# A change to a kernel

A Trainium2 kernel in raw Bass. Each change is traced through the code before it is run; then its result is given, and at the end why.

## The inputs

From the reference program:

~~~python
D_MODEL = 1024
BATCH = 1
SEQ = 512
DEPTH = 2
GRID_W = 64
CTX_LEN = 256
HEAD_DIM = 64
D_CONV = 512
CONV_K = 31
NA_HEADS = 8
NA_MAX_ROWS = 8
NA_COLS = 16
WA_HEADS = 8
WA_KV_HEADS = 2
WA_WINDOW = 128
WA_BLOCK = 128
ROPE_BASE = 10000.0
EPS = 1e-6
D_NA = NA_HEADS * HEAD_DIM
D_WA = WA_HEADS * HEAD_DIM
D_WA_KV = WA_KV_HEADS * HEAD_DIM
SPLIT_SIZES = (2 * D_CONV, D_CONV, D_NA, D_NA, D_NA, D_NA, D_WA, D_WA_KV, D_WA_KV, D_WA, 3 * D_MODEL)
D_IN = sum(SPLIT_SIZES)
SPLIT_POINTS = tuple(int(v) for v in np.cumsum(SPLIT_SIZES)[:-1])
SPLIT_STARTS = (0,) + SPLIT_POINTS
N_MIXERS = 2
LRU_WIDTH = 1280
LRU_BLOCKS = 10
LRU_BLOCK_W = LRU_WIDTH // LRU_BLOCKS
LRU_CONV = 4
LRU_C = 8.0
N_HEADS = 16
N_KV = 4
GROUP = N_HEADS // N_KV
N_BRANCH = 3
CMP_BLOCK = 32
CMP_STRIDE = 16
CMP_HIDDEN = 256
SEL_BLOCK = 64
N_SELECT = 8
WINDOW = 512
Q_BLOCK = 64
FORCED_BONUS = 1e4
NEG = -1e30
Q_COLS = N_HEADS * HEAD_DIM
KV_COLS = 2 * N_KV * HEAD_DIM
D_FF = 3072
FFN_CONV = 3
def setup_inputs(seed=0):
    out = dict(first_inputs(seed))
    for name, value in second_inputs(seed + 1).items():
        if name != "x":
            out[name + "_2"] = value
    return out
def setup_inputs(seed=0):
    import zlib
    import numpy as np
    out = dict(_drawn_inputs(seed))
    spreads = {}
    factors = {'norm_g': 8.0,
     'b_ada': 3.615,
     'conv_b': 8.0,
     'cln_g': 8.0,
     'cln_b': 8.0,
     'na_q_norm': 8.0,
     'na_k_norm': 8.0,
     'na_rpb': 8.0,
     'wa_q_norm': 8.0,
     'wa_k_norm': 8.0,
     'wa_sink': 8.0,
     'lru_gate_b_2': 180.096,
     'nsa_cmp_b1_2': 64.0,
     'ffn_conv_b_2': 30.648,
     'lru_norm_g_2': 64.0,
     'lru_conv_b_2': 64.0,
     'lru_gate_w_2': 47.424,
     'lru_a_param_2': 62.04,
     'nsa_norm_g_2': 8.0,
     'nsa_w_in_2': 3.337,
     'nsa_cmp_pos_2': 8.0,
     'nsa_cmp_w1_2': 5.437,
     'nsa_cmp_w2_2': 4.496,
     'nsa_w_out_2': 3.132,
     'ffn_norm_g_2': 8.0,
     'lru_w_in_2': 8.0,
     'lru_conv_w_2': 8.0,
     'lru_w_out_2': 8.0}
    for name, (base, spread) in spreads.items():
        noise = np.random.default_rng([zlib.crc32(name.encode()), seed]).standard_normal(out[name].shape)
        drawn = base * np.exp(spread * noise) if base else spread * noise
        out[name] = jnp.asarray(drawn.astype(out[name].dtype))
    for name, factor in factors.items():
        out[name] = (out[name] * factor).astype(out[name].dtype)
    return out
~~~

## The kernel

This version passes the check below. Parts that the changes do not touch are left out, as marked.

~~~python
import itertools
import math
from contextlib import ExitStack
import numpy as np
import concourse.bass as bass
from concourse import mybir
F32 = mybir.dt.float32
F32R = mybir.dt.float32r
ALU = mybir.AluOpType
ACT = mybir.ActivationFunctionType
AX = mybir.AxisListType
S = 512
# ... lines 13 to 17 left out
NRAW = 3
NSPL = 3
# ... lines 20 to 34 left out
SM_N = _n
# ... lines 36 to 49 left out
        self.count, self.latest, self.at, self.seen = {}, {}, {}, {}
# ... lines 51 to 57 left out
    def did(self, name, *keys, by=1):
        n = self.count[name] = self.count.get(name, 0) + by
        self.latest[name.split("_")[0]] = (name, n)
        for k in keys:
            self.at.setdefault(k, []).append((name, n))
        return self.sem(name), by
# ... lines 64 to 66 left out
    def due(self, who, *keys):
        need, seen = {}, self.seen.setdefault(who, {})
        for k in listed(keys):
            for name, n in (self.known[k] if self.known is not None else ()):
                if n > seen.get(name, 0):
                    need[name] = seen[name] = n
        return [(self.sem(name), n) for name, n in sorted(need.items())]
# ... lines 74 to 77 left out
        self.slot, self.after = {}, {}
    def take(self, name):
        i = self.idle.pop(0)
        self.slot[name], self.after[name] = i, self.free[i]
    def release(self, name, *keys):
        i = self.slot[name]
        assert i not in self.idle
        self.idle.append(i)
        self.free[i] = list(keys)
    def of(self, name):
        return self.slots[self.slot[name]]
# ... lines 89 to 98 left out
        self.banks, self.free, self.held, self.after = banks, free, {}, {}
    def take(self, name, which):
        self.held[name] = which
        self.after[name] = listed([self.free[i] for i in which])
        for i in which:
            self.free[i] = None
    def release(self, name, *keys):
        for i in self.held[name]:
            self.free[i] = list(keys)
    def of(self, name):
        return self.banks[self.held[name][0]]
class Inert:
    def then_inc(self, sem, by): return self
    def wait_ge(self, sem, n): return self
    def matmul(self, *a, **k): return self
    def transpose(self, *a, **k): return self
    def activation(self, *a, **k): return self
    def preload_act_table_set(self, *a): return self
    def tensor_copy(self, *a, **k): return self
    def tensor_tensor(self, *a, **k): return self
# ... lines 119 to 133 left out
R768 = [(0, 512, 0), (512, 256, 512)]
# ... lines 135 to 196 left out
class Plan:
    def __init__(self, PS, STAT, T, U):
        self.pairs, self.stat = Ring(PS), Ring(STAT)
        self.tmp = self.T_ring = Ring(T)
        self.W, self.wj, self.parts = [], {}, {}
        self.steps, self.sub = {}, {}
        self.orders, self.banks, self.pts = {}, {}, {}
        self.begin()
        for L in range(2):
            self.mix(L)
        self.tmp = Ring(U)
# ... lines 208 to 211 left out
    def chunk(self, name, part, args):
        self.wj[name, part] = len(self.W)
        self.W.append(args)
    def linear(self, name, parts):
        self.pairs.take(name)
        self.parts[name] = parts
        for i, (args, _) in enumerate(parts):
            self.chunk(name, i, args)
# ... lines 220 to 234 left out
    def rms(self, sq):
        for k in range(8):
            self.tmp.take(("h", sq, k))
            if k:
# ... lines 239 to 256 stand in the diff
        for i in range(6):
            self.pairs.take(("x", i))
            self.pairs.release(("x", i), ("x", i))
        self.pairs.take("roots0")
# ... lines 261 to 264 left out
    def border(self):
        self.win(("cb", 1, 0), 1, 512)
        self.win(("ca", 1, 0), 1, 0)
        for k in range(8):
            self.tick(3, k)
# ... lines 270 to 273 left out
    def win(self, name, L, col):
        self.linear(name, [((f"w_in{L}", col // 128, 0, 1024, 1), list(range(8)))])
    def mix(self, L):
# ... lines 277 to 282 left out
        for m in range(8):
            nm = ("wo", L, m)
            self.linear(nm, [((f"w_o{L}", m, 0, 1024, 1), list(range(8)))])
# ... lines 286 to 304 left out
    def branch(self, L, br):
# ... lines 306 to 380 left out
        for ph in range(5):
# ... lines 382 to 391 left out
            steps, at = [], {k: list(v) for k, v in late.items()}
            for kind, m, col in chunks:
                for k, v in chain(kind, m).items():
                    at.setdefault(len(steps) + k, []).extend(v)
                steps += lin(kind, m, col)
            n = len(steps)
# ... lines 398 to 407 left out
                    at.setdefault(1 if f else 18, []).extend(to)
            made, late = woven(steps, at, 0, n, heads(ph - 1))
            order += tapped(made, 3 if L == 0 else 5, ph > 0) + ([("gate", L, br, ph - 1, f) for f in range(2)] if ph else [])
        assert not late
# ... lines 412 to 420 stand in the diff
        def merge(m):
            return lin("mg", m, cm) + [("mgev", ("mg", L, br, m))]
        def proj(m):
            nm = ("pj", L, br, m)
# ... lines 425 to 437 left out
        for m in range(4):
            steps, at = lin("cg", m, 1024), (3, 5, 2, 2)[m]
            order += beside(steps[0:at] + conv[m] + steps[at:] + [("cgev", ("cg", L, br, m))])
# ... lines 441 to 447 left out
        return order + (tick(30) + tick(31) + [("modend", L, 2)] if L == 0 else [])
    def attn(self, L, br):
# ... lines 450 to 453 left out
        p2, p3 = lent.slots
        B = self.banks[L, br] = Banks([p2[:, 0:512], p2[:, 512:1024], p3[:, 0:512], p3[:, 512:1024]],
                                      [lent.free[0], lent.free[0], lent.free[1], lent.free[1]])
        pt = self.pts[L, br] = Ring([0, 1])
        turn, tmp, pairs = 0, self.tmp, self.pairs
        for u in order:
            kind, nm = u[0], u[1]
            if kind == "lin":
                if u[2] == 0:
                    woven = nm[0] in ("ak", "aq", "av", "ag") or nm[0] == "mg" and nm[3] < 3 + br
                    self.linear(nm, [((u[3], u[4], 0, 128 * u[5], POOLED if woven and L and br else 1), list(range(u[5])))])
# ... lines 465 to 620 left out
        self.bank, self.mbank = Ring(banks[0:5], free[0:5]), Ring(banks[5:8], free[5:8])
# ... lines 622 to 631 left out
        bank, tmp = self.bank, self.tmp
# ... lines 633 to 646 left out
        elif u[0] in ("vt", "gt"):
# ... lines 648 to 714 left out
        at = {(2, 4): [("const",)], (5, 3): [("gt", ("n", 20))], (5, 5): [("gl", 0)], (5, 7): [("gl", 1)], (6, 1): [("gl", 2)], (6, 3): [("gl", 3)],
              (12, 4): [("hid", 0)], (13, 0): [("c2", 0)], (13, 4): [("c2out", 0)], (16, 2): [("hid", 1)], (16, 6): [("c2", 1)], (17, 0): [("c2out", 1)]}
# ... lines 717 to 785 left out
def build(nc, t, out):
    ctx = ExitStack()
    def sb(name, shape, dt=F32, stack=ctx):
        return stack.enter_context(nc.sbuf_tensor(name, shape, dt))
    with ctx:
        X = sb("X", [128, 8, S])
        RAW = [sb(f"RAW{i}", [128, 1024]) for i in range(NRAW)]
        WH = [sb(f"WH{i}", [128, 1024], F32R) for i in range(NSPL)]
        WL = [sb(f"WL{i}", [128, 1024], F32R) for i in range(NSPL)]
        CO = sb("CO", [128, 512])
        MODS = [sb(f"MOD{i}", [128, 24, 2]) for i in range(2)]
        AB = sb("AB", [128, 8, 2])
        EPSC = sb("EPSC", [128, 1])
# ... lines 799 to 805 stand in the diff
        SMA = sb("SMA", [128, SM_1], F32, both)
        with ExitStack() as first:
            sb("gapx", [128, 16 * NT], F32, first)
            MW = [sb(f"MW{i}", [128, 512], F32, first) for i in range(NMOD)]
# ... lines 810 to 813 left out
        HH, HL, Y, CC, CSG, APD, CGH, CGL = ([None, None] for _ in range(8))
        OO, QA, QB, KA, KB, VV, QG, PT, AGH, AGL = ({} for _ in range(10))
        MKR, IDR, RC, ER, BS, BT = ([None, None] for _ in range(6))
        for L in range(2):
# ... lines 818 to 908 left out
        ident, ones, bones, rmat = (CO[:, 128 * i:128 * i + 128] for i in range(4))
        sems = ExitStack()
        E = Events(lambda name: sems.enter_context(nc.semaphore("s_" + name)))
        did, due, here = E.did, E.due, E.here
        P = Plan([PS[:, i, :] for i in range(4)], [STAT[:, i, :] for i in range(8)], T, U)
        pairs, stat = P.pairs, P.stat
        def smc(a, b):
            return SMA[:, a:b] if a < SM_1 else SM[:, a - SM_1:b - SM_1]
        def sm(name, a=0, n=None):
            o, w = SM_AT[name]
            return smc(o + a, o + a + (w - a if n is None else n))
        def xa(k, a0, n):
            return X[:, k, a0:a0 + n] if a0 < S else XC2[:, k, a0 - S:a0 - S + n]
        def buf(name):
            return (P.T_ring if name in P.T_ring.slot else P.tmp).of(name)
        def was(name):
            return (P.T_ring if name in P.T_ring.slot else P.tmp).after[name]
# ... lines 926 to 928 left out
        half = {j: i % NSPL for i, j in enumerate(rounded)}
        earlier = {j: ("wfree", rounded[i - NSPL]) if i >= NSPL else None for i, j in enumerate(rounded)}
        def sp_loads(sp, upto):
            while done["sync"] <= min(upto, len(P.W) - 1):
# ... lines 933 to 936 left out
                sp.dma_start(RAW[j % NRAW][:, 0:n], t[name][i, :, c0:c0 + n]).then_inc(*did(f"q_w{j % NRAW}", ("raw", j), by=16))
                done["sync"] += 1
        def act_split(act, upto):
            while done["act"] <= min(upto, len(P.W) - 1):
                j = done["act"]
                n, how = P.W[j][3:5]
                if how and how != POOLED:
                    for w in due("act", ("raw", j), earlier[j]):
                        act.wait_ge(*w)
                    act.activation(WH[half[j]][:, 0:n], RAW[j % NRAW][:, 0:n], ACT.Copy).then_inc(*did("act_whi", ("whi", j)))
                done["act"] += 1
        def dve_split(dve, upto):
            while done["dve"] <= min(upto, len(P.W) - 1):
                j = done["dve"]
                n, how = P.W[j][3:5]
                if how == 1:
                    for w in due("dve", ("whi", j)):
                        dve.wait_ge(*w)
                    dve.tensor_tensor(WL[half[j]][:, 0:n], RAW[j % NRAW][:, 0:n], WH[half[j]][:, 0:n].bitcast(F32), ALU.subtract).then_inc(*did("dve_wlo", ("wlo", j)))
                done["dve"] += 1
        def pool_split(pool, its):
            for j in its:
                n = P.W[j][3]
                for w in due("pool", ("whi", j)):
                    pool.wait_ge(*w)
                done["turn"] += 1
                pool.tensor_tensor(WL[half[j]][:, 0:n], RAW[j % NRAW][:, 0:n], WH[half[j]][:, 0:n].bitcast(F32), ALU.subtract).then_inc(*did("pool_wlo", ("wlo", j), ("turn", done["turn"])))
        def pool_weights(pool, upto):
            while done["pool"] <= min(upto, len(P.W) - 1):
                j = done["pool"]
                n, how = P.W[j][3:5]
                if how == POOLED:
                    for w in due("pool", ("raw", j), earlier[j], ("turn", done["turn"])):
                        pool.wait_ge(*w)
                    pool.tensor_copy(WH[half[j]][:, 0:n], RAW[j % NRAW][:, 0:n]).then_inc(*did("pool_whi", ("whi", j)))
                    pool_split(pool, [j])
                done["pool"] += 1
        def ahead(name, part=0):
            return P.wj[name, part] + NSPL - 1
        def pe_linear(pe, name, rhs, ranges, need, among=None):
# ... lines 977 to 979 left out
            for part, (_, ks) in enumerate(parts):
# ... lines 981 to 995 left out
                mm.then_inc(*did("pe_lin", ("wfree", j), ("lin", name) if part == len(parts) - 1 else ("linpart", name, part)))
# ... lines 997 to 1050 left out
        def dve_rms(dve, sq, hh, hl, need, scale_of, bias_of, split=None):
# ... lines 1052 to 1054 left out
            def low(k):
                h = buf(("h", sq, k))
                for q, (a0, n, c) in enumerate(ranges):
# ... lines 1058 to 1060 left out
                    if bi is None:
                        dve.tensor_tensor(lo, h[:, a0:a0 + n], hi, ALU.subtract).then_inc(*did("dve_h", ("hl", sq, k)))
                    else:
                        dve.scalar_tensor_tensor(lo, h[:, a0:a0 + n], bi, hi, ALU.add, ALU.subtract).then_inc(*did("dve_h", ("hl", sq, k)))
# ... lines 1065 to 1077 left out
        def act_rms(act, sq, hh, bias_of, split=None):
            for k in range(8):
# ... lines 1080 to 1082 left out
                for q, (a0, n, c) in enumerate(R768 if sq == "in" else R512):
                    for w in due("act", ("hx", sq, k, q), ("sh0", k // 2) if sq == "in" else None):
                        act.wait_ge(*w)
                    if bias_of(k, q) is None:
                        act.activation(hh[:, k, a0:a0 + n], h[:, a0:a0 + n], ACT.Copy).then_inc(*did("act_h", ("hh", sq, k, q)))
# ... lines 1088 to 1128 left out
        def dve_context_low(dve, k):
            for w in due("dve", ("hhc", k)):
                dve.wait_ge(*w)
            dve.scalar_tensor_tensor(HL[1][:, k, S:NT], context(k), MODS[1][:, k, 1:2], HH[1][:, k, S:NT].bitcast(F32), ALU.add, ALU.subtract).then_inc(*did("dve_h", ("hlc", k)))
# ... lines 1133 to 1148 left out
        def sp_begin(sp):
            sp.dma_start(SMA[:, :], t["sm"][:, 0:SM_1]).then_inc(*did("q_sm", ("sm",), by=16))
# ... lines 1151 to 1163 left out
        def pe_begin(pe):
# ... lines 1165 to 1169 left out
            for i in range(8, 32):
# ... lines 1171 to 1173 left out
                if i == 18:
# ... lines 1175 to 1177 left out
                    for a0, n, c in R768:
                        mm = pe.matmul(ps[:, c:c + n], ones, DG[:, a0:a0 + n], start=True, stop=True)
                    mm.then_inc(*did("pe_sq", ("roots",)))
        def pe_turn(pe, i):
# ... lines 1182 to 1184 left out
            for k in range(8):
                mm = pe.transpose(ps[:, 128 * k:128 * k + 128], XT[i][:, 128 * k:128 * k + 128], ident)
            mm.then_inc(*did("pe_x", ("xp", i)))
        def pe_piece(pe, i):
            c, k = divmod(i, 8)
            for w in due("pe", ("mw", i), ("cs",), ("row0", c - 2) if c >= 2 else pairs.after["mod0"]):
                pe.wait_ge(*w)
            pe.matmul(rows0(c)[0:2, :], CS[:, 2 * k:2 * k + 2], MW[i % NMOD][:, :], start=(k == 0), stop=(k == 7)).then_inc(*did("pe_mod", ("mm0", i)))
        def pe_turn0(pe, c):
            for w in due("pe", ("row0", c), ("co",), ("ab0", c - 2) if c >= 2 else pairs.after["modt0"]):
                pe.wait_ge(*w)
            for m in range(4):
                mm = pe.transpose(turned0(c)[:, 2 * m:2 * m + 2], ROW[0:2, c % 2, 128 * m:128 * m + 128], ident[0:2, 0:2])
            mm.then_inc(*did("pe_modt", ("turn0", c)))
        def act_row0(act, c):
            for w in due("act", ("mm0", 8 * c + 7), ("turn0", c - 2) if c >= 2 else None):
                act.wait_ge(*w)
            act.activation(ROW[0:2, c % 2, :], rows0(c)[0:2, :], ACT.Copy).then_inc(*did("act_row", ("row0", c)))
        def pe_mod_end(pe, c):
            ps = pairs.of(("modt", c))
            if ("modt", c) in KEEP_OWN:
                for w in due("pe", pairs.after["modt", c], ("co",)):
                    pe.wait_ge(*w)
                spare["part"] = ps[:, 768:1024]
# ... lines 1209 to 1227 stand in the diff
            dst = MODS[L][:, m0:m0 + n, :]
            key = ("mods",) if 0 <= c < 3 else None
# ... lines 1230 to 1242 stand in the diff
                act.dma_start(XT[i][:, :], src).then_inc(*did(f"q_xt{i}", ("xt", i), by=16))
# ... lines 1244 to 1252 stand in the diff
                    act.wait_ge(*w)
                act.activation(XQ[:, :], XT[i][:, :], ACT.Square, accum_out=NM[:, i:i + 1]).then_inc(*did("act_sq", ("xsum", i)))
            act_row0(act, 0)
            for w in due("act", ("root0", 0)):
# ... lines 1257 to 1263 left out
        def dve_begin(dve):
            for w in due("dve", ("sm",)):
                dve.wait_ge(*w)
            dve.tensor_scalar(B1, sm("b_ada0", 8, 8), 1.0, None, ALU.add).then_inc(*did("dve_mod", ("b1",)))
            for i in range(6):
                for w in due("dve", ("xp", i)):
# ... lines 1270 to 1278 stand in the diff
            dve_turn0(dve, 0)
            for w in due("dve", ("root0", 2)):
                dve.wait_ge(*w)
            dve.scalar_tensor_tensor(NM[:, 24:30], NM[:, 16:22], -0.5, NM[:, 16:22], ALU.mult, ALU.mult).then_inc(*did("dve_rs", ("root0", 3)))
            for w in due("dve", ("root0", 3)):
# ... lines 1284 to 1288 left out
            for i in range(6):
                for w in due("dve", ("root0", 5), ("co",)):
                    dve.wait_ge(*w)
                dve.tensor_scalar(DG[:, 128 * i:128 * i + 128], ident, NM[:, 16 + i:17 + i], None, ALU.mult).then_inc(*did("dve_rs", ("dg",)))
# ... lines 1293 to 1295 left out
        def dve_turn0(dve, c):
# ... lines 1297 to 1299 left out
            dve.tensor_tensor(MODS[0][:, 2 * c:2 * c + 2, :], ps[:, 0:4].rearrange("p (k q) -> p k q", k=2), sm("b_ada0", 2 * c, 2).unsqueeze(2).broadcast_to([128, 2, 2]), ALU.add).then_inc(*did("dve_mod", ("sh0", c)))
            for f in range(2):
                k = 2 * c + f
                dve.tensor_scalar(AB[:, k, :], ps[:, 4 + 2 * f:6 + 2 * f], B1[:, k:k + 1], sm("norm_g0", k, 1), ALU.add, ALU.mult).then_inc(*did("dve_mod", ("ab0", c)))
        def dve_decay(dve):
            ap_ = sm("a_param")
            for w in due("dve", ("sm",), ("lin", ("wo", 1, 0))):
# ... lines 1307 to 1313 left out
        def dve_softplus(dve):
            ap_ = sm("a_param")
# ... lines 1316 to 1343 left out
            dve.tensor_tensor(C8[:, 5, :], C8[:, 5, :], C8[:, 4, :], ALU.add).then_inc(*did("dve_c8", ("c8c",)))
            for w in due("dve", ("c8c",)):
                dve.wait_ge(*w)
            dve.tensor_scalar(C8[:, 6, :], C8[:, 5, :], -8.0, None, ALU.mult).then_inc(*did("dve_c8", ("c8done",)))
# ... lines 1348 to 1361 stand in the diff
            return lambda k: (HH[L][:, k, :], HL[L][:, k, :])
        def hneed(L):
            sq = "in" if L == 0 else ("o", 0)
            return lambda k: ("hl", sq, k)
        def following(L, m, kind):
            return P.wj[(kind, 1, 1), 0] if (L, m) == (1, 0) else ahead((kind, L, m))
# ... lines 1368 to 1375 left out
        def pe_conv(pe, L):
            here("pe", ("conv", L))
            FIRST = {(0, 0): {2: lambda: pe_turn0(pe, 3)}, (1, 0): {2: lambda: pe_tick(pe, 3, 5), 4: lambda: pe_tick(pe, 3, 6), 6: lambda: pe_tick(pe, 3, 7)}}
            for m in range(4):
                pe_linear(pe, ("cb", L, m), hsrc(L), RX[L], hneed(L), FIRST.get((L, m)))
# ... lines 1381 to 1383 left out
        def act_conv(act, L):
            here("act", ("conv", L))
            for m in range(4):
# ... lines 1387 to 1391 left out
                for w in due("act", ("lin", ("cb", L, m)), was(("csg", L, m))):
# ... lines 1393 to 1397 left out
        def dve_taps(dve, L):
            cw = SM_AT[f"conv_w{L}"][0]
            for group in (((0,), (1,), (2,), (3,)) if L == 0 else ((0, 1), (2, 3))):
                for k in range(31):
                    for m in group:
                        for a0, n, o in segs(L):
                            src, wt = APD[L][m][:, o - 15 + k:o - 15 + k + n], smc(cw + 31 * m + k, cw + 31 * m + k + 1)
                            dst = CC[L][:, m, a0:a0 + n]
                            if k == 0:
                                for w in due("dve", ("glu", L, m)):
                                    dve.wait_ge(*w)
                                dve.tensor_scalar(dst, src, wt, sm(f"conv_b{L}", m, 1), ALU.mult, ALU.add).then_inc(*did("dve_tap", ("tap", L, m, k, a0)))
                            else:
                                for w in due("dve", ("tap", L, m, k - 1, a0)):
                                    dve.wait_ge(*w)
                                dve.scalar_tensor_tensor(dst, src, wt, dst, ALU.mult, ALU.add).then_inc(*did("dve_tap", ("tap", L, m, k, a0), ("tap", L, m, k)))
# ... lines 1414 to 1438 left out
        def act_ln(act, L, u):
            ntk = NTK[L]
            for m in range(4) if u[0] in ("ln1", "ln3") else ():
# ... lines 1442 to 1445 left out
                else:
                    for w in due("act", ("lny", L, m), ("sm",)):
                        act.wait_ge(*w)
                    act.activation(CC[L][:, m, :], CC[L][:, m, :], ACT.Silu, bias=sm(f"cln_b{L}", m, 1), scale=sm(f"cln_g{L}", m, 1)).then_inc(*did("act_ln", ("lns", L, m)))
            if u[0] == "ln2":
                act_rsqrt(act, ("ln", L), ntk)
            if u[0] == "ln4":
# ... lines 1453 to 1455 left out
                act.activation(CGH[L][:, m, :], CSG[L][:, m, :], ACT.Copy).then_inc(*did("act_g", ("cgh", L, m)))
        def dve_ln(dve, L, u):
# ... lines 1458 to 1481 left out
            if u[0] == "ln4":
# ... lines 1483 to 1488 left out
                dve.tensor_tensor(CGL[L][:, m, :], CSG[L][:, m, :], CGH[L][:, m, :].bitcast(F32), ALU.subtract).then_inc(*did("dve_g", ("cgl", L, m)))
# ... lines 1490 to 1502 left out
        def ranges_of(L, kind):
            return R768 if kind in ("ak", "av") else RX[L]
# ... lines 1505 to 1518 left out
        spare = {}
        def pe_keep(pe, n):
            if n:
                dst = spare["part"]
            for _ in range(n):
                pe.matmul(dst, ident, CO[:, 0:256], start=False, stop=False, skip_group_check=True)
        def pe_step(pe, L, u):
            nm, k, n = u[1], u[2], u[5]
            ps, j = pairs.of(nm), P.wj[nm, 0]
            hi, lo = WH[half[j]], WL[half[j]]
# ... lines 1529 to 1534 left out
                xh, xl, need = *hsrc(L)(k), [hneed(L)(k), ("hlc", k) if L and nm[0] in ("ak", "av") else None]
            if k == 0 and nm in KEEP_OWN:
                for w in due("pe", pairs.after[nm], ("co",)):
                    pe.wait_ge(*w)
                spare["part"] = ps[:, 768:1024]
# ... lines 1540 to 1546 stand in the diff
            if k == n - 1:
                mm.then_inc(*did("pe_lin", ("wfree", j), ("lin", nm)))
        def pe_attn(pe, L, br):
            here("pe", ("attn", L, br))
            B = P.banks[L, br]
            for u in P.orders[L, br]:
                pe_keep(pe, KEEP.get(u, 0))
# ... lines 1554 to 1571 left out
                elif u[0] == "tick":
# ... lines 1573 to 1577 left out
        def pe_norm(pe, L, br, u):
# ... lines 1579 to 1586 left out
            else:
                for w in due("pe", (nm, "y"), pairs.after[nm, "p3"]):
                    pe.wait_ge(*w)
                pe.matmul(pairs.of((nm, "p3"))[:, 0:S], rmat, buf((nm, "q"))[:, 0:S], start=True, stop=True).then_inc(*did("pe_nrm", (nm, "rot")))
# ... lines 1591 to 1620 left out
        def pe_rows(pe, L, br, u, B):
            p, f, half = u[3:]
# ... lines 1623 to 1672 left out
        def act_set(act, L, br):
            for w in due("act", ("attn", L, br), ("co",)):
                act.wait_ge(*w)
            act.activation(KB[L, br][64:65, :, :].rearrange("p s (a n) -> p (s a) n", n=128), ones[64:65, :].unsqueeze(1).broadcast_to([1, 12, 128]), ACT.Copy).then_inc(*did("act_mk", ("kone", L, br)))
            if br:
                for w in due("act", ("attn", L, br), ("wmask", L)):
                    act.wait_ge(*w)
                act.activation(IDR[L][:, :], ident, ACT.Copy).then_inc(*did("act_mk", ("masks", L)))
                act.activation(MKR[L][:, :], PT[L, 1][0][:, 0:256], ACT.Copy).then_inc(*did("act_mk", ("masks", L)))
        def act_attn(act, L, br):
# ... lines 1683 to 1687 left out
            for u in P.orders[L, br]:
# ... lines 1689 to 1706 left out
                elif u[0] == "yhl":
# ... lines 1708 to 1710 left out
                    act.activation(HH[L][:, k, 0:ntk], Y[L][:, k, :], ACT.Copy).then_inc(*did("act_yh", ("yh", L, k)))
                elif u[0] == "out":
                    act_out(act, L, br, nm, u[2])
                elif u[0] == "vev":
                    for dst, src in moved(br, "av", buf((nm, "v")), pairs.of(nm), NT):
                        for w in due("act", ("lin", nm), was((nm, "v"))):
                            act.wait_ge(*w)
                        act.activation(dst, src, ACT.Copy).then_inc(*did("act_v", (nm, "v")))
# ... lines 1719 to 1738 left out
                elif u[0] == "split":
# ... lines 1740 to 1742 left out
                    for dst, src in gated(L, br, AGH[L, br][:, m, :], OO[L, br][:, m, :]):
                        for w in due("act", ("gated", L, br, m, 0), ("gated", L, br, m, 1), ("attnout", L, br)):
                            act.wait_ge(*w)
                        act.activation(dst, src, ACT.Copy).then_inc(*did("act_g", (nm, "hi")))
# ... lines 1747 to 1768 left out
        def act_out(act, L, br, nm, f):
# ... lines 1770 to 1781 left out
            for dst, at, key in to:
                for w in due("act", done_, scores_read(L, br, p - 1, f), ("attn", L, br)):
                    act.wait_ge(*w)
                act.activation(dst, y[at:at + 64, 0:n], ACT.Copy).then_inc(*did("act_st", (nm, key), (nm, "out", f)))
        def act_rows(act, L, br, u, B):
            p, f, half = u[3:]
            a0, n = (512, 256) if half else (0, 512)
            row = QB[L, br][64:65, f, a0:a0 + n]
            for w in due("act", ("rowt",) + u[1:], (("aq", L, br, p), "out", f)):
                act.wait_ge(*w)
            act.activation(row, B.of(u)[0:1, 0:n], ACT.Copy, scale=-1.0).then_inc(*did("act_row", ("row",) + u[1:]))
        def act_sink(act, L, br, u):
            p, f = u[3:]
            before = ("sk", L, br, p, 0) if f else ("sk", L, br, p - 1, 1) if p else ("ez", L)
            for half, (a0, n, c) in enumerate(RX[L]):
                row = QB[L, br][64:65, f, a0:a0 + n]
                for w in due("act", ("row", L, br, p, f, half), before):
                    act.wait_ge(*w)
                act.activation(ER[L][half][64:65, 0:n], row.bitcast(F32), ACT.Exp, bias=sm(f"sink{L}", 2 * p + f, 1)[64:65, :]).then_inc(*did("act_row", ("es", L, br, p, f, half)))
# ... lines 1801 to 1814 left out
        def dve_attn(dve, L, br, tg):
# ... lines 1816 to 1819 left out
            for u in P.orders[L, br]:
# ... lines 1821 to 1829 left out
                elif u[0] == "set":
                    for w in due("dve", ("sm",), ("attn", L, br)):
                        dve.wait_ge(*w)
                    dve.tensor_scalar(QG[L, br][:, :], sm(f"wa_q{L}" if br else f"na_q{L}"), 0.125, None, ALU.mult).then_inc(*did("dve_qg", ("qg", L, br)))
# ... lines 1834 to 1862 left out
                elif u[0] == "split":
# ... lines 1864 to 1866 left out
                    for (dst, src), (hi, _) in zip(gated(L, br, AGL[L, br][:, m, :], OO[L, br][:, m, :]), gated(L, br, AGH[L, br][:, m, :].bitcast(F32), OO[L, br][:, m, :])):
                        for w in due("dve", (nm, "hi"), ("gated", L, br, m, 0), ("gated", L, br, m, 1), ("attnout", L, br)):
                            dve.wait_ge(*w)
                        dve.tensor_tensor(dst, src, hi, ALU.subtract).then_inc(*did("dve_g", (nm, "lo")))
# ... lines 1871 to 1875 left out
                elif u[0] in ("pjev", "paev"):
                    m, by, key = nm[3], ("cm" if u[0] == "paev" else "mg",) + nm[1:], "yc" if u[0] == "paev" else "yp"
# ... lines 1878 to 1880 left out
                    dve.tensor_tensor(sg, sg, pairs.of(nm)[:, 0:ntk], ALU.mult).then_inc(*did("dve_y", (key,) + nm[1:]))
# ... lines 1882 to 1884 left out
                elif u[0] == "yhl":
# ... lines 1886 to 1888 left out
                    dve.tensor_tensor(HL[L][:, k, 0:ntk], Y[L][:, k, :], HH[L][:, k, 0:ntk].bitcast(F32), ALU.subtract).then_inc(*did("dve_yl", ("yl", L, k)))
# ... lines 1890 to 1910 left out
        def dve_rotate(dve, L, nm):
            q0, b, p3 = buf((nm, "q")), buf((nm, "s")), pairs.of((nm, "p3"))
            for w in due("dve", (nm, "rot"), (nm, "y"), ("rope", L)):
                dve.wait_ge(*w)
            dve.tensor_tensor(b[:, 0:S], p3[:, 0:S], RC[L][:, S:2 * S], ALU.mult).then_inc(*did("dve_q", (nm, "b")))
# ... lines 1916 to 1919 left out
        def dve_out(dve, L, br, nm, f):
            kind, p, n = nm[0], nm[3], tokens(L, nm[0])
            y = buf((nm, "q"))
            if kind == "ak":
                dst, hi, key = (KB[L, br][0:64, 0, 0:n], KA[L, br][0:64, 0, 0:n], "h0") if f == 0 else (KB[L, br][0:64, 1, 0:n], KA[L, br][64:128, 1, 0:n], "p1")
            else:
                dst, hi, key = (QA[L, br][64:128, 0, 0:n], QA[L, br][0:64, 0, 0:n], "h0") if f == 0 else (QA[L, br][64:128, 1, 0:n], QB[L, br][64:128, 1, 0:n], "p1")
            for w in due("dve", (nm, key), scores_read(L, br, p - 1, f), ("attn", L, br)):
                dve.wait_ge(*w)
            dve.tensor_tensor(dst, y[64 * f:64 * f + 64, 0:n], hi.bitcast(F32), ALU.subtract).then_inc(*did("dve_st", (nm, "out", f)))
        def dve_max(dve, L, br, u, B):
# ... lines 1931 to 1936 left out
            if t_ < 4 and not br:
                p3, kind_ = ps.rearrange("p (a n) -> p a n", a=2), (0, 1, 1, 2)[t_]
                dve.tensor_tensor_reduce(p3, p3, BS[L][:, kind_:4:3 - kind_, :], 1.0, -1e38, ALU.add, ALU.max, mx[:, t_:t_ + 1]).then_inc(*did("dve_mx", ("mx",) + u[1:]))
            elif t_ < 0:
# ... lines 1941 to 1943 left out
                dve.scalar_tensor_tensor(mx[:, 0:4], mx[:, 0:4], sm(f"sink{L}", 2 * p + f, 1), mx[:, 8:12], ALU.max, ALU.max).then_inc(*did("dve_mx", ("mxs", L, br, p, f, 0)))
            elif t_ == 4:
                dve.tensor_reduce(mx[:, 4:6], ps.rearrange("p (a n) -> p a n", a=2), AX.X, ALU.max).then_inc(*did("dve_mx", ("mx",) + u[1:]))
                if br:
                    for w in due("dve", ("mx",) + u[1:]):
                        dve.wait_ge(*w)
                    dve.tensor_scalar(mx[:, 4:6], mx[:, 4:6], sm(f"sink{L}", 2 * p + f, 1), None, ALU.max).then_inc(*did("dve_mx", ("mxs", L, br, p, f, 1)))
# ... lines 1951 to 1965 left out
        def pool_attn(pool, L, br):
            ntk = NTK[L]
            pool_weights(pool, P.wj[("ak", L, br, 0), 0] + 1)
# ... lines 1969 to 1977 left out
            for u in P.orders[L, br]:
# ... lines 1979 to 1982 left out
                elif u[0] == "out" and not (L and br):
# ... lines 1984 to 1988 left out
                    else:
                        to = [(QB[L, br][64:128, 1, 0:n], 64, "p1")] if f else [(QB[L, br][0:64, 0, 0:n], 0, "p0")]
                    for dst, at, key in to:
                        for w in due("pool", (nm, "y2") if br else (nm, "y"), scores_read(L, br, p - 1, f), ("turn", done["turn"])):
# ... lines 1993 to 2000 stand in the diff
                    pool_bias_by_key(pool, L, 2 * u[3] + u[4] + 1, [("ba", L, br, u[3], u[4], k) for k in (2, 3)])
                elif u == ("split", ("ag", L, br, 0)):
                    here("pool", ("attnout", L, br))
                elif u[0] == "gate":
# ... lines 2005 to 2021 left out
        def sp_attn(sp, L):
            sp_loads(sp, P.wj[("ak", L, 1, 0), 0] + 2)
# ... lines 2024 to 2027 left out
        def sp_lru(sp):
            sp_loads(sp, P.wj[("rx", 0), 0] + 4)
            for w in due("sync", ("mix", 1), ("sqm", ("o", 1), 7)):
                sp.wait_ge(*w)
            sp.dma_start(SM[:, :], t["sm"][:, SM_1:]).then_inc(*did("q_sm2", ("sm2",), by=16))
# ... lines 2033 to 2068 left out
        def dve_mix(dve, L):
# ... lines 2070 to 2078 left out
            for m in range(8):
# ... lines 2080 to 2086 left out
                if (L, m) == (0, 4):
                    for q in range(2):
                        for w in due("dve", ("mods",), ("sm",)):
                            dve.wait_ge(*w)
                        dve.scalar_tensor_tensor(AB[:, :, q], MODS[1][:, 8:16, q], 1.0, sm("norm_g1"), ALU.add, ALU.mult).then_inc(*did("dve_ab", ("ab", 1)))
# ... lines 2092 to 2126 left out
        def act_next(act, sq, m):
            if sq in NEXT:
# ... lines 2129 to 2131 left out
                act.activation(xh[:, m, :], X[:, m, 0:S], ACT.Identity, scale=sm(NEXT[sq], m, 1)).then_inc(*did("act_h", ("xh", sq, m)))
            act_square(act, sq, m, ("x2", sq, m))
            if sq == LAST:
# ... lines 2135 to 2137 left out
                act.activation(y, X[:, m, 0:S], ACT.Identity, scale=sm("final_g", m, 1)).then_inc(*did("act_fy", ("fy", m)))
# ... lines 2139 to 2152 left out
        def dve_next(dve, sq, m):
# ... lines 2154 to 2156 left out
            dve.scalar_tensor_tensor(xl[:, m, :], X[:, m, 0:S], sm(NEXT[sq], m, 1), xh[:, m, :].bitcast(F32), ALU.mult, ALU.subtract).then_inc(*did("dve_h", ("xl", sq, m)))
# ... lines 2158 to 2164 left out
        def act_ffn(act, i):
            for m in range(24):
# ... lines 2167 to 2177 left out
                act.activation(FGH[i][:, m, :], u, ACT.Copy).then_inc(*did("act_g", ("fgh", i, m)))
# ... lines 2179 to 2182 left out
        def dve_ffn(dve, i):
            sq = FFN_IN[i]
            cw, cb = SM_AT[f"ffn_cw{i}"][0], SM_AT[f"ffn_cb{i}"][0]
            for m in range(24):
# ... lines 2187 to 2213 left out
                dve.tensor_tensor(FGL[i][:, m, :], u, FGH[i][:, m, :].bitcast(F32), ALU.subtract).then_inc(*did("dve_g", ("fgl", i, m)))
# ... lines 2215 to 2228 left out
        def pe_recur(pe, m):
# ... lines 2230 to 2238 left out
            mm.then_inc(*did("pe_gate", ("gmm", m), ("wfree", j)))
# ... lines 2240 to 2270 left out
        def act_round(act, m):
# ... lines 2272 to 2274 left out
            act.activation(XS[m % 3][:, 0, :], buf((nm, "xc"))[:, 0:S], ACT.Copy).then_inc(*did("act_xs", (nm, "hi")))
        def act_gates(act, m):
# ... lines 2277 to 2280 left out
            act.activation(RG[:, m, :], pp[:, 0:S], ACT.Sigmoid, bias=sm("gate_b", m, 1)).then_inc(*did("act_rg", ("rgate", m)))
            act.activation(IG[:, m, :], pp[:, 512:1024], ACT.Sigmoid, bias=sm("gate_b", 10 + m, 1)).then_inc(*did("act_rg", ("igate", m)))
# ... lines 2283 to 2299 left out
        def act_low(act, m):
            for w in due("act", ("rym", m)):
                act.wait_ge(*w)
            act.activation(LGh[:, m, :], buf((("ry", m), "g"))[:, 0:S], ACT.Copy).then_inc(*did("act_g", ("lgh", m)))
        def dve_lru(dve):
            for turn in range(12):
# ... lines 2306 to 2312 left out
                if turn < 10:
# ... lines 2314 to 2316 left out
                    dve.tensor_tensor(XS[turn % 3][:, 1, :], buf((nm, "xc"))[:, 0:S], XS[turn % 3][:, 0, :].bitcast(F32), ALU.subtract).then_inc(*did("dve_xs", (nm, "lo")))
# ... lines 2318 to 2340 left out
        def dve_low(dve, m):
            for i in LOWS[m]:
                for w in due("dve", ("lgh", i), ("rym", i)):
                    dve.wait_ge(*w)
                dve.tensor_tensor(LGl[:, i, :], buf((("ry", i), "g"))[:, 0:S], LGh[:, i, :].bitcast(F32), ALU.subtract).then_inc(*did("dve_g", ("lgl", i)))
        def dve_taken(dve, m):
# ... lines 2347 to 2356 left out
            dve.tensor_scalar(xc, pa[:, 0:S], smc(cw + 4 * m, cw + 4 * m + 1), sm("lru_conv_b", m, 1), ALU.mult, ALU.add).then_inc(*did("dve_c", (nm, "c", 0)))
# ... lines 2358 to 2405 left out
        def pool_nsa(pool):
# ... lines 2407 to 2415 left out
            for u in P.norder:
# ... lines 2417 to 2419 left out
                elif u[0] == "q0":
# ... lines 2421 to 2424 left out
                    pool.tensor_copy(by_tile(Q2[0][64:128, :, :], qt), QCO[64:128, 0:4, qt:qt + 1].broadcast_to([64, 4, 128])).then_inc(*did("pool_q", ("q0c", qt), ("pool", "n", turn)))
# ... lines 2426 to 2440 left out
                elif u[0] == "q2":
# ... lines 2442 to 2451 left out
                    pool.tensor_copy(to[64:128, :, :].rearrange("p h (t q) -> p h t q", t=4), QCO[64:128, 4 * g:4 * g + 4, :].unsqueeze(3).broadcast_to([64, 4, 4, 128])).then_inc(*did("pool_q", ("q2c", g), ("pool", "n", turn)))
# ... lines 2453 to 2475 left out
        def pe_nsa_linear(pe, u):
# ... lines 2477 to 2482 left out
            if k == 7:
                mm.then_inc(*did("pe_lin", ("wfree", j), ("lin", nm)))
# ... lines 2485 to 2492 left out
        def pe_compress(pe, u):
            kv = u[1]
            if u[0] == "w1":
# ... lines 2496 to 2502 left out
                mm.then_inc(*did("pe_acc", ("wlo", j), ("wfree", j), *([("accm", kv)] if (m, c) == (1, 1) else [])))
# ... lines 2504 to 2516 left out
            mm.then_inc(*did("pe_acc", ("c2", kv)))
        def pe_compressed(pe, u):
            qt, ps = u[1], nbank.of(u)
            if u[0] == "c1":
# ... lines 2521 to 2525 left out
                mm.then_inc(*did("pe_cs", ("cs",) + u[1:]))
# ... lines 2527 to 2577 left out
        def act_nsa(act):
            here("act", ("nsa",))
            for u in P.norder:
# ... lines 2581 to 2586 left out
                elif u[0] == "const":
                    for w in due("act", ("nmask",)):
                        act.wait_ge(*w)
                    act.activation(MKN[:, :], TBH[0][:, 0:128], ACT.Copy).then_inc(*did("act_mk", ("masks", "n")))
# ... lines 2591 to 2637 left out
                    act.activation(by_tile(Q2[g % 2][64:68, :, :], qt), mbank.of(u)[0:4, 0:512].rearrange("p (h q) -> p h q", h=4), ACT.Copy).then_inc(*did("act_row", ("nrow", g, qt)))
# ... lines 2639 to 2949 left out
        for write in programs:
# ... lines 2951 to 3027 left out
    pairs = [(0, 0), (0, 3), (1, 0), (1, 1), (2, 1), (2, 2), (3, 2), (3, 3)]
# ... lines 3029 to 3036 left out
def layout(i):
# ... lines 3038 to 3054 left out
    sm = np.zeros((128, SM_N), np.float32)
# ... lines 3056 to 3101 left out
~~~

## The check

Each version is built for the chip and then run in the instruction-level simulator with its race detector on. The run must end, and the outputs must be finite and agree with the reference within bounds. A version can fail by a data race, a semaphore race, a deadlock, NaN or inf, wrong values, a read of memory that it has not written, or a refusal by the build. The simulator fills memory that was never written with NaN and refuses most reads of bytes that still belong to an earlier tile. The race detector takes semaphore waits and drains, with what follows from them, as order. Queue order serves between TensorE's matmuls and transposes, except in the row-tile case below; on another engine it does not order a compute instruction's write after an earlier compute instruction's read, whatever the distance. It also counts as data races, when nothing orders them, two engines on one PSUM bank and 32-partition quadrant, reads included; two matmuls from different row tiles of one tiling mode into one bank and quadrant; and two Pool instructions in which different Q7 cores both read or both write the same 16 partitions, the cores being counted from each operand's start partition. A wait on an engine's compute instruction covers its earlier compute instructions. Most reads of SBUF or PSUM bytes last written under another tensor's name are refused, padding included.

## Change 1, to the kernel above

~~~diff
--- before.py
+++ after.py
@@ -239,18 +239,15 @@
                 self.tmp.release(("h", sq, k - 1), ("hl", sq, k - 1))
         self.tmp.release(("h", sq, 7), ("hl", sq, 7))
     def mod_end(self, c):
-        halves = (("row", c, 0), ("row", c, 1))[:1 if c >= 0 else 2]
-        for x in halves:
-            self.tmp.take(x)
+        self.tmp.take(("row", c))
         self.pairs.release(("mod", c), ("row", c))
         self.pairs.take(("modt", c))
-        for x in halves:
-            self.tmp.release(x, ("modt", c))
+        self.tmp.release(("row", c), ("modt", c))
         self.pairs.release(("modt", c), ("modv", c))
     def tick(self, c, k):
         if k == 0:
             self.pairs.take(("mod", c))
-        self.chunk(("mod", c, k), 0, ("w_ada0g", k, 0, 1024, 2) if c < 0 else ("w_ada1", 8 * c + k, 0, 768, 2 if c < 3 else 0))
+        self.chunk(("mod", c, k), 0, ("w_ada0g", k, 0, 1024, 0) if c < 0 else ("w_ada1", 8 * c + k, 0, 768, 0))
     def begin(self):
         self.pairs.take("mod0")
         self.pairs.take("modt0")
@@ -412,9 +409,9 @@
         order += [("split", ("ag", L, br, m)) for m in range(4)]
         spots = iter(range(-2, 30))
         def beside(steps):
-            out = list(steps)
+            out, half_ = list(steps), len(steps) // 2
             if L == 0 and not br and (i := next(spots)) >= 0:
-                out += tick(i)
+                out[half_:half_] = tick(i)
             return out
         def tick(i):
             return ([("modend", L, i // 8 - 2)] if i % 8 == 1 and i > 8 else []) + [("tick", i // 8 - 1, i % 8)]
@@ -799,7 +796,6 @@
         STAT = sb("STAT", [128, 8, 8])
         PS = ctx.enter_context(nc.psum_tensor("PS", [128, 4, 1024], F32))
         CS = sb("CS", [128, 16])
-        C4 = sb("C4", [128, 8, 4], F32R)
         both = ExitStack()
         T = [sb(f"T{i}", [128, NT], F32, both) for i in range(6)]
         XC2 = sb("XC2", [128, 8, NCTX], F32, both)
@@ -1209,19 +1205,21 @@
                 pe_keep(pe, KEEP_OWN["modt", c])
             for w in due("pe", ("row", c), pairs.after["modt", c], ("co",)):
                 pe.wait_ge(*w)
+            row = buf(("row", c))
             for m in range(6 if c >= 0 else 8):
-                f, i = (0, m) if c >= 0 else divmod(m, 4)
-                mm = pe.transpose(ps[:, 4 * m:4 * m + rows_of(c)], buf(("row", c, f))[0:rows_of(c), 128 * i:128 * i + 128], ident[0:rows_of(c), 0:rows_of(c)])
+                p, i = (0, m) if c == 3 else (32 * (m // 2), m % 2)
+                mm = pe.transpose(ps[:, 4 * m:4 * m + 2], row[p:p + 2, 128 * i:128 * i + 128], ident[p:p + 2, p:p + 2])
             mm.then_inc(*did("pe_modt", ("modt", c)))
-        def rows_of(c):
-            return 2 if c == 3 else 4
+        def mod_rows(c):
+            if c == 3:
+                return [(slice(0, 2), 768)]
+            return [(slice(32 * g, 32 * g + 2), 256) for g in range(3 if c >= 0 else 4)]
         def act_mod_end(act, c):
-            n = 768 if c >= 0 else 512
-            for f in range(1 if c >= 0 else 2):
-                row = buf(("row", c, f))
-                for w in due("act", ("mm", c, 7), was(("row", c, f))):
+            row, ps = buf(("row", c)), pairs.of(("mod", c))
+            for p, n in mod_rows(c):
+                for w in due("act", ("mm", c, 7), was(("row", c))):
                     act.wait_ge(*w)
-                act.activation(row[0:rows_of(c), 0:n], pairs.of(("mod", c))[0:rows_of(c), n * f:n * f + n], ACT.Copy).then_inc(*did("act_row", ("row", c)))
+                act.activation(row[p, 0:n], ps[p, 0:n], ACT.Copy).then_inc(*did("act_row", ("row", c)))
         def dve_mod_end(dve, c):
             n, L, m0 = (6, 1, 6 * c) if c >= 0 else (8, 0, 16)
             p3 = pairs.of(("modt", c))[:, 0:4 * n].rearrange("p (m q) -> p m q", m=n)
@@ -1230,13 +1228,7 @@
             gate = ("gates", L) if c in (-1, 2, 3) else None
             for w in due("dve", ("modt", c), ("sm",)):
                 dve.wait_ge(*w)
-            dve.tensor_tensor(dst, p3[:, :, 0:2], sm(f"b_ada{L}", m0, n).unsqueeze(2).broadcast_to([128, n, 2]), ALU.add).then_inc(*did("dve_mod", ("modb", c), *([("modv", c), gate] if c == 3 else [])))
-            if c == 3:
-                return
-            for w in due("dve", ("modb", c)):
-                dve.wait_ge(*w)
-            dve.tensor_tensor(dst, dst, p3[:, :, 2:4], ALU.add).then_inc(*did("dve_mod", ("modv", c), *[x for x in (key, gate) if x]))
-        cs3 = CS[:, :].rearrange("p (k q) -> p k q", k=8)
+            dve.tensor_tensor(dst, p3[:, :, 0:2], sm(f"b_ada{L}", m0, n).unsqueeze(2).broadcast_to([128, n, 2]), ALU.add).then_inc(*did("dve_mod", ("modv", c), *[x for x in (key, gate) if x]))
         def act_begin(act):
             for i in range(6):
                 src = t["x"][128 * i:128 * i + 128, :] if i < 4 else t["ctx"][128 * (i - 4):128 * (i - 4) + 128, :]
@@ -1244,9 +1236,6 @@
             for w in due("act", ("sm",)):
                 act.wait_ge(*w)
             act.activation(CS[:, :], sm("cc"), ACT.Silu).then_inc(*did("act_cs", ("cs",)))
-            for w in due("act", ("cs",)):
-                act.wait_ge(*w)
-            act.activation(C4[:, :, 0:2], cs3, ACT.Copy).then_inc(*did("act_cs", ("c2",)))
             act.preload_act_table_set("natural_log_exp_and_others")
             for i in range(6):
                 for w in due("act", ("xt", i), ("xsum", i - 1) if i else None):
@@ -1270,9 +1259,6 @@
                     dve.wait_ge(*w)
                 dst = X[:, :, 128 * i:128 * i + 128] if i < 4 else XC2[:, :, 128 * i - S:128 * i - S + 128]
                 dve.tensor_copy(dst, pairs.of(("x", i)).rearrange("p (k n) -> p k n", k=8)).then_inc(*did("dve_x", ("x", i)))
-            for w in due("dve", ("c2",)):
-                dve.wait_ge(*w)
-            dve.tensor_tensor(C4[:, :, 2:4], cs3, C4[:, :, 0:2].bitcast(F32), ALU.subtract).then_inc(*did("dve_c4", ("c4",)))
             for w in due("dve", [("xsum", i) for i in range(6)]):
                 dve.wait_ge(*w)
             dve.tensor_scalar(NM[:, 8:14], NM[:, 0:6], 1.0 / 1024, EPS, ALU.mult, ALU.add).then_inc(*did("dve_rs", ("root0", 0)))
@@ -1348,14 +1334,17 @@
             dve.tensor_scalar(C8[:, 7, :], C8[:, 5, :], 8.0, None, ALU.mult).then_inc(*did("dve_c8", ("c8done",)))
         def pe_tick(pe, c, k):
             j, ps = P.wj[("mod", c, k), 0], pairs.of(("mod", c))
-            whole = not P.W[j][4]
-            for w in due("pe", ("raw" if whole else "wlo", j), ("c4",), ("cs",), pairs.after["mod", c]):
+            for w in due("pe", ("raw", j), ("cs",), pairs.after["mod", c]):
                 pe.wait_ge(*w)
-            spare["part"] = ps[:, 768:1024] if 0 <= c and k < 7 else None
-            for q, wt in enumerate((RAW[j % NRAW],) if whole else (WH[half[j]], WL[half[j]])):
-                for a0, n, o in R768 if c >= 0 else [(0, 512, 0), (512, 512, 512)]:
-                    mm = pe.matmul(ps[0:2 if whole else 4, o:o + n], CS[:, 2 * k:2 * k + 2] if whole else C4[:, k, :], wt[:, a0:a0 + n], start=(k == 0 and q == 0), stop=(k == 7 and (whole or q == 1)))
-            mm.then_inc(*did("pe_mod", ("mm", c, k), ("wlo", j) if whole else ("wfree", j)))
+            spare["mod"] = ps[:, 768:1024] if k < 7 else None
+            c2, raw = CS[:, 2 * k:2 * k + 2], RAW[j % NRAW]
+            if c == 3:
+                for a0, n, o in R768:
+                    mm = pe.matmul(ps[0:2, o:o + n], c2, raw[:, a0:a0 + n], start=(k == 0), stop=(k == 7))
+            else:
+                for g in range(3 if c >= 0 else 4):
+                    mm = pe.matmul(ps[32 * g:32 * g + 2, 0:256], c2, raw[:, 256 * g:256 * g + 256], start=(k == 0), stop=(k == 7))
+            mm.then_inc(*did("pe_mod", ("mm", c, k), ("wlo", j)))
         def nothing(*a):
             return None
         def hsrc(L):
@@ -1540,7 +1529,7 @@
                 pe_keep(pe, KEEP_OWN[nm])
             for w in due("pe", ("wlo", j), pairs.after[nm], need):
                 pe.wait_ge(*w)
-            spare["part"] = ps[:, 768:1024] if k < n - 1 else None
+            spare["part"] = ps[:, 768:1024] if k < n - 1 else spare.get("mod")
             for a, w_, c in ranges_of(L, nm[0]):
                 for q, (wt, x) in enumerate(((hi, xh), (hi, xl), (lo, xh))):
                     mm = pe.matmul(ps[:, c:c + w_], wt[:, 128 * k:128 * k + 128], x[:, a:a + w_], start=(k == 0 and q == 0), stop=(k == n - 1 and q == 2))
@@ -1993,8 +1982,6 @@
                             pool.wait_ge(*w)
                         done["turn"] += 1
                         pool.tensor_copy(dst, y[at:at + 64, 0:n]).then_inc(*did("pool_st", (nm, key), (nm, "out", f), ("turn", done["turn"])))
-                elif u[0] == "tick":
-                    pool_split(pool, [P.wj[("mod",) + u[1:], 0]])
                 elif u[0] == "max" and not br and u[5] == 3 and (u[3], u[4]) != (3, 1):
                     pool_bias_by_query(pool, L, 2 * u[3] + u[4] + 1, [("mx", L, br, u[3], u[4], j) for j in range(4)])
                 elif u[0] == "st" and not br and u[5] == 3 and (u[3], u[4]) != (3, 1):
~~~

### Trace

1. The diff by hunk.
- `mod_end` (plan): one `tmp` slot `("row", c)` instead of one or two.
- `tick`: every modulation chunk gets `how = 0`, so no split into `WH`/`WL`.
- `beside`: the tick moves from the end of `steps` to index `len(steps)//2`.
- `C4` is removed, with its ScalarE copy (`c2`) and its VectorE subtract (`c4`).
- `pe_mod_end`: for c ≠ 3 the transposes read `row[p:p+2]` with p = 32·(m//2) and `ident[p:p+2, p:p+2]`; the output is now `ps[:, 4m:4m+2]`.
- `act_mod_end`: copies two rows at partitions 0, 32, 64 (and 96).
- `dve_mod_end`: one add, which carries `modv`, `key`, `gate`.
- `pe_tick`: plain fp32 matmuls from `RAW` into `ps[32g:32g+2, 0:256]`; sets `spare["mod"]`.
- `pe_step`: after the last k, `spare["part"]` falls back to `spare.get("mod")`.
- `pool_attn`: the tick's `pool_split` is removed.

2. Weight path. With `how = 0`, `act_split` (`if how and how != POOLED`), `dve_split` (`how == 1`) and `pool_weights` all skip the chunk. `pe_tick` waits on `("raw", j)` and posts `("wlo", j)` on its last matmul, so that key still has a producer once Pool's subtract is gone. The Pool wait on `("whi", j)` and one `turn` count leave with the block; `("turn", done["turn"])` names the latest remaining count. The waits of `sp_loads` and the definition of `rounded` are left out.

3. Removed `C4` blocks. The waits that go: ScalarE on `("cs",)`, VectorE on `("c2",)`, TensorE on `("c4",)`. `CS` is now read only by TensorE in the printed lines, and both `pe_piece` and `pe_tick` wait on `("cs",)`. SBUF use shrinks.

4. `pe_tick` by hand, c = -1. k = 0: g = 0..3 write partitions 0:2, 32:34, 64:66, 96:98, columns 0:256 of the pair's first bank, each with `start=True`. Does a later `start` wipe an earlier group? The Trainium skill, PSUM — Partial Sum Buffer, limits the cleared region to the bank times the quadrants written, so the four groups are independent. All four read operands from partition 0 with K = 128, so they differ in column tile only. k = 1..7 accumulate; k = 7 stops. `raw[:, 768:1024]` for g = 3 lies inside the 1024 loaded columns; for c = 0..2, g ≤ 2 reaches column 768, the chunk's length. The operands are fp32 on both sides and the output starts at a multiple of 32.

5. `act_mod_end`. It waits on `("mm", c, 7)` and `was(("row", c))`, then copies `ps[p, 0:256]` to `row[p, 0:256]` for each group, exactly the bytes the matmuls wrote. The three or four copies write different partitions. `("row", c)` collects every increment, so `due` waits up to the highest count, for both the transposes and the release of the `mod` pair.

6. Values. Transpose m takes group m//2, columns 128·(m%2) onward, which is weight column 256·(m//2) + 128·(m%2) = 128m. For m = 5 that is 640, for m = 7 it is 896: feature block m, as before. `dve_mod_end` reads `p3[:, :, 0:2]`, the columns 4m:4m+2 that each transpose writes; columns 4m+2:4m+4 are unwritten and no longer read. The hi and lo sum is replaced by the full fp32 product, so the arithmetic holds.

7. The transposes' tiles. First `modend` in program order: `tick(i)` with i = 9 gives c = 9//8 − 2 = −1, eight transposes.
- m = 0, 1: `row[0:2]`, `ident[0:2, 0:2]`, output columns 0:2 and 4:6.
- m = 2, 3: `row[32:34]`, `ident[32:34, 32:34]`, columns 8:10 and 12:14.
- m = 4, 5: partitions 64:66, columns 16:18 and 20:22.
- m = 6, 7: partitions 96:98, columns 24:26 and 28:30.
The Trainium skill, TensorE: Matmul & The Clock Gate, states that a transpose is a matmul and that the tile's row comes from the partition where the SBUF operands start, at 0, 32, 64 or 96. The operands are legal, both starting at p. With K = 2 these are row tiles 0, 1, 2, 3 of one tiling mode.

8. Where do they land? Every output is `ps[:, ...]`, all 128 partitions, columns below 30 fp32, bytes 0 to 120 of the first 2 KiB bank of the `("modt", c)` pair. So m = 1 (row tile 0) and m = 2 (row tile 1) write the same bank on all four quadrants. Does anything order them? The loop holds no wait: the only `wait_ge` calls come before it (`("row", c)`, `pairs.after["modt", c]`, `("co",)`), and the only increment, `did("pe_modt", ("modt", c))`, sits on the last transpose. Queue order is all there is, and the check excludes it across row tiles. The Trainium skill, PSUM — Partial Sum Buffer, states that different row tiles cannot use one bank at the same time and that software has to synchronise them; disjoint columns do not help. Before the change every transpose read from partition 0, one row tile. This is a PSUM bank conflict, fixed by the instruction stream, and it repeats at m = 3→4 and m = 5→6, and for c = 0, 1, 2. For c = 3, p = 0 throughout and no conflict arises.

9. `spare["mod"]`. It is `ps[:, 768:1024]`, the second bank of the `mod` pair, for k < 7, and `None` from k = 7. For c ≠ 3 the tick uses only the first bank, so keep matmuls touch no live data. For c = 3 the second bank holds columns 512:768 under an open group; keeps use `start=False` on columns 768:1024 and clear no bits. Could a keep collide with ScalarE's read of the pair? That read follows `("mm", c, 7)`. `spare["part"]` copies the value at a linear's last step, so a copy taken before tick k = 7 could survive it; a tick placed by `beside` now sits mid-list, so further steps of a linear likely reassign it. For c ≠ 3 ScalarE reads only the first bank. The new `pe_tick` no longer sets `spare["part"]`, so a keep outside a `mod` period may find `None`; `KEEP` is left out, so whether a build error can result is not decided here.

10. Moved tick. Within `beside` the plan and all engines walk one order list, so ring takes and chunk indices follow the new position. The `("mod", c)` pair and `modend` slots are taken mid-linear, with one more pair possibly held; the ring has four pairs, and the lines that take and release them are mostly left out. With `NRAW` = 3, a tick chunk holds its `RAW` slot until `("wlo", j)`; the linear under way has its chunk j−1 already split, so no cycle shows in the printed lines.

11. Weighing. Steps 2 to 6 close. Steps 9 and 10 leave a possible build error or hang that rests on unseen lines. Step 8 is certain on every schedule: transposes from row tiles 0 to 3 write one bank and the same quadrants of the `("modt", -1)` pair with no semaphore between them. The run is expected to stop there, at the first `pe_mod_end`, with a data race.

Verdict before the run: it fails with a data race (chance of passing: 9 in 100).

### Result

The version failed with a data race.

~~~text
PsumBankConflict: PSUM bank conflict (core 0): PE WRITE(PS) and the earlier PE WRITE(PS) both use PSUM bank 4, partitions 0-31, and nothing orders them: the earlier instruction is PE instruction #2252 and engine PE is only synchronized with PE instructions through #2238. PSUM collision: two Tensor Engine matmuls from different row tiles (stationary operands at SBUF partitions 0 and 32, tiling mode 32x128) write the same PSUM bank quadrant (partitions 0-127 and 0-127) without ordering. The PE array runs different row tiles of one tiling mode concurrently; on trn2 this is NRT error 1004 (PSUM_COLLISION) at 4 or more fp32 columns per matmul and silently wrong sums at 1-2 columns.
Prior Instruction I-2598 :  PE Matmult out=[dt.float32@PS_set+2052:[[4096, 128], [1, 2]]] in=[dt.float32@CO_set:[[512, 2], [1, 2]], dt.float32@T1_set+128:[[768, 2], [1, 128]]] start_tensor_calc=True stop_tensor_calc=True is_transpose=True tile_size=(32, 128) tile_position=(0, 0) 
Current Instruction I-2599 :  PE Matmult out=[dt.float32@PS_set+2056:[[4096, 128], [1, 2]]] in=[dt.float32@CO_set+16416:[[512, 2], [1, 2]], dt.float32@T1_set+24576:[[768, 2], [1, 128]]] start_tensor_calc=True stop_tensor_calc=True is_transpose=True tile_size=(32, 128) tile_position=(32, 0) 
~~~

## Trying a fix

Step 8 found it: offsets 2052 and 2056 are columns 4 and 8 of m = 1 and m = 2, read at partitions 0 and 32, both in bank 4. With the outputs left in one bank, a wait or an explicit drain is needed wherever p changes; four row tiles exceed the pair's two banks, so separation by bank alone fails.

~~~diff
--- before.py
+++ after.py
@@ -1209,4 +1209,8 @@
             for m in range(6 if c >= 0 else 8):
                 p, i = (0, m) if c == 3 else (32 * (m // 2), m % 2)
+                if p and i == 0:
+                    mm.then_inc(*did("pe_modt", ("modp", c, m)))
+                    for w in due("pe", ("modp", c, m)):
+                        pe.wait_ge(*w)
                 mm = pe.transpose(ps[:, 4 * m:4 * m + 2], row[p:p + 2, 128 * i:128 * i + 128], ident[p:p + 2, p:p + 2])
             mm.then_inc(*did("pe_modt", ("modt", c)))
~~~

Each change of row tile now waits for the previous group's last transpose, which covers that group; m = 2, 4 and 6 are all mended, for c = -1 to 2. The final increment still completes "modt", and every count stays on TensorE, so no cycle arises. The remaining risk is a hidden second fault: a stale spare["part"] reaching a released pair, or a slot hang from the moved tick, both resting on left-out lines. Chance of passing: 77 in 100.

The patched version passed the check.

The run confirms that ordering the row groups cures the fault in the simulator; the patched version was not run on a chip. The patch gives up the overlap of row tiles. "m = 2, 4 and 6 are all mended, for c = -1 to 2" is too wide: `range(6 if c >= 0 else 8)` gives m = 6 for c = -1 alone. The `spare["mod"]` and `beside` hunks passed along with it, not tested alone.

## Why change 1 failed

The deciding rule, which the Trainium skill's page PSUM — Partial Sum Buffer supports, is that two different row tiles of one tiling mode must not write one bank and quadrant unless something orders them. Before the change, all these transposes read from partition 0, one row tile, where queue order serves. A chip would be harmed: with outputs of 2 columns, both the message and that page give silently wrong sums (not run).

The trace in hindsight. The forecast was right. Step 8 decided it, on the row tiles of step 7: it named m = 1 against m = 2, the pair that the message prints. Step 2 rested on left-out lines (`sp_loads` waits, `rounded`), step 9 on `KEEP` and the guess "likely reassign it", step 10 on unseen ring takes. The program built, so `spare["part"]` raised no build error. The patched version leaves the `pe_tick`, `spare["mod"]` and `beside` edits alone and passes the check, so the doubts of steps 9 and 10 showed no fault in the simulator. The message does not print c; -1 is likely.

To carry over. When a change moves the SBUF start partition of small-K matmuls or transposes to 32, 64 or 96, check which PSUM bank and quadrants each one writes: different row tiles of one tiling mode into one bank and quadrant need a semaphore wait or a drain between them, or separate banks, even at disjoint columns.
